# A change to a kernel

A Trainium2 kernel in raw Bass. Each change is traced through the code before it is run; then its result is given, and at the end why.

## The inputs

From the reference program:

~~~python
D_MODEL = 2048
BATCH = 1
SEQ = 256
DEPTH = 1
DEC_BATCH = 8
DEC_SEQ = 4
PAST_LEN = 1024
PAGE_SIZE = 128
HEAD_DIM = 128
A_GROUPS = ((128, 1), (512, 4), (2048, 16))
A_HPG = 2
A_HEADS = A_HPG * len(A_GROUPS)
A_QBLK = 128
B_HEADS = 4
B_BLOCK = 256
B_TOPK = 3
B_QBLK = 128
C_CHUNK = 128
C_GROUPS = 4
C_GROUP_DIM = 128
C_WIDTH = C_GROUPS * C_GROUP_DIM
D_WINDOWS = (2, 4, 8, 16)
D_GROUP_DIM = 128
D_WIDTH = len(D_WINDOWS) * D_GROUP_DIM
D_STATE = max(D_WINDOWS) - 1
D_FF = 5632
CONV_W = 3
REL_BUCKETS = 32
REL_MAX_EXACT = 16
REL_MAX_DIST = 2048
N_BIAS_HEADS = A_HEADS + B_HEADS
N_BRANCH = 4
EPS = 1e-6
NEG = -1e30
A_W = A_HEADS * HEAD_DIM
A_OUT = A_HPG * HEAD_DIM
B_W = B_HEADS * HEAD_DIM
OFF_AQ = 0
OFF_AK = OFF_AQ + A_W
OFF_AV = OFF_AK + A_W
OFF_BQ = OFF_AV + A_W
OFF_BK = OFF_BQ + B_W
OFF_BV = OFF_BK + B_W
OFF_C = OFF_BV + B_W
OFF_D = OFF_C + 2 * C_WIDTH
OFF_G = OFF_D + D_WIDTH
N_IN = OFF_G + N_BRANCH * D_MODEL
~~~

The reference program's inputs, by name, type and shape:

~~~text
x_prompt: float32 [1, 256, 2048]
x_sample: float32 [8, 4, 2048]
cache_win0: float32 [1, 8, 128, 2, 2, 128]
cache_win1: float32 [1, 8, 512, 2, 2, 128]
cache_win2: float32 [1, 8, 1024, 2, 2, 128]
cache_k: float32 [1, 80, 128, 4, 128]
cache_v: float32 [1, 80, 128, 4, 128]
page_table: int32 [8, 8]
state_pool: float32 [1, 8, 15, 512]
state_conv: float32 [1, 8, 2, 11264]
rel_bias_table: float32 [32, 10]
norm_mix_pre: float32 [1, 2048]
w_in: float32 [1, 2048, 13568]
c_ln_g: float32 [1, 512]
c_ws: float32 [1, 4, 128, 128]
c_bs: float32 [1, 4, 128]
d_w: float32 [1, 4, 128, 128]
d_scale: float32 [1, 512]
p_a: float32 [1, 256, 2048]
p_b: float32 [1, 512, 2048]
p_c: float32 [1, 512, 2048]
p_d: float32 [1, 512, 2048]
w_o: float32 [1, 2048, 2048]
norm_mix_post: float32 [1, 2048]
norm_ffn_pre: float32 [1, 2048]
w_up: float32 [1, 2048, 11264]
conv_w: float32 [1, 3, 11264]
conv_b: float32 [1, 11264]
w_down: float32 [1, 5632, 2048]
norm_ffn_post: float32 [1, 2048]
~~~

## The kernel

This version passes the check below. Parts that the changes do not touch are left out, as marked.

~~~python
from contextlib import ExitStack
import numpy as np
import concourse.bass as bass
from concourse import mybir
F32 = mybir.dt.float32
F32R = mybir.dt.float32r
I32 = mybir.dt.int32
ALU = mybir.AluOpType
ACT = mybir.ActivationFunctionType
AX = mybir.AxisListType
P = 128
D_MODEL, KC = 2048, 16
NP_TOK, NB, NT = 256, 8, 4
NS = NB * NT
TOK = NP_TOK + NS
DILATION = (1, 4, 16)
TAPS = 128
A_HEADS, B_HEADS, HPG = 6, 4, 2
N_HEADS = A_HEADS + B_HEADS
PAST, PAGE, NPG = 1024, 128, 8
WIN_LEN = (128, 512, 1024)
BLOCK_KEYS, N_BLOCKS = 256, 4
D_WIN = (2, 4, 8, 16)
HIST = 15
D_FF = 5632
FC = D_FF // P
SCALE = 128.0 ** -0.5
EPS = 1e-6
NEG = -1e30
Q_A, K_A, V_A, Q_B, K_B, V_B, U_C, V_C, X_D, N_MIX = 0, 6, 12, 18, 22, 26, 30, 34, 38, 42
OFF_G = N_MIX * P
O_CHUNK = (0, 2, 6, 10)
P_CHUNKS = (2, 4, 4, 4)
N_O = 14
SEG = 4
UNIT_COLS = 512
N_RAW, N_SPLIT = 4, 2
U_MIX = 44
U_GATE = U_MIX + 4 * 20
U_FFN = U_GATE + 16
XE = HIST + NP_TOK + NB * (HIST + NT)
XS = HIST + NP_TOK
HW = 2 + NP_TOK + NB * (2 + NT)
HS = 2 + NP_TOK
TAIL = 2 + NB * 2
class Count:
    def __init__(self, sem, known, key):
        self.sem, self.known, self.key = sem, known, key
        self.n, self.round = 0, None
    def step(self, name, by=1):
        self.n += by
        self.known[self.key, name] = (self.n, self.round)
        return by
    def begin(self, loop):
        self.start, self.round = self.n, loop
    def end(self, rounds):
        self.known[self.key, "per", self.round] = self.n - self.start
        self.n = self.start + rounds * (self.n - self.start)
        self.round = None
    def at(self, name, i=None, back=0):
        n, loop = self.known.get((self.key, name), (1, None))
        if loop is None:
            return n
        per = self.known.get((self.key, "per", loop), 0)
        n -= back * per
        assert n >= 0, (self.key, name)
        return n if i is None else i * per + n
def constants():
    def bucket(dist):
        n = np.maximum(dist, 0)
        big = 16 + (np.log(np.maximum(n, 1) / 16) / np.log(128.0) * 16).astype(np.int64)
        return np.where(n < 16, n, np.minimum(big, 31))
    def onehot(dist, ok):
        dist, ok = np.broadcast_arrays(np.asarray(dist), np.asarray(ok))
        rows = np.where(ok, bucket(dist), 32)
        return (rows[None] == np.arange(33).reshape((33,) + (1,) * rows.ndim)).astype(np.float32)
# ... lines 77 to 95 left out
    return {"c_prompt": prompt.reshape(33, 4 * 384), "c_sample": sample, "c_ramp": ramp,
            "c_spread": spread, "c_same": same, "c_rank": np.tile(np.arange(1, 5, dtype=np.float32), (16, 1))}
S_PAST, S_W0 = 0, PAST + 3
S_W1, S_W2 = S_W0 + 131, S_W0 + 259
S_CAUSAL = S_W2 + 64
S_SELF = S_CAUSAL + NT * NB * NS
S_ALL = S_SELF + NT * NB * NS
def build(nc, known, d, o, ctx):
    def sem(name):
        return ctx.enter_context(nc.semaphore(name))
    base = (nc.sbuf_base + 63) // 32 * 32
    CH = TOK * 4
    R_XN = base
    R_Z = R_XN + 2 * KC * CH
    R_RAW = R_Z + 49152
    R_SPLIT = R_RAW + N_RAW * 8192
    R_M = R_SPLIT + 2 * N_SPLIT * 8192
    R_VTOK = R_M + N_O * CH
    R_U = R_VTOK + 2 * 1280 * 4 + 256
    R_SMALL = R_M + 2 * KC * CH
    assert R_U + 10240 <= R_SMALL
    def sb(name, shape, dt, at):
        return nc.alloc_sbuf_tensor_at(name, shape, dt, offset=at)
    small = [R_SMALL]
    def keep(name, shape, dt=F32):
        n = 4
        for s in shape[1:]:
            n *= s
        at = small[0]
        small[0] += (n + 31) // 32 * 32
        return sb(name, shape, dt, at)
    xn_hi = sb("xn_hi", [P, KC, TOK], F32R, R_XN)
    xn_lo = sb("xn_lo", [P, KC, TOK], F32R, R_XN + KC * CH)
    Z = sb("Z", [P, N_MIX, TOK], F32, R_Z)
# ... lines 130 to 135 left out
    oh_prompt = sb("oh_prompt", [33, 4, 384], F32, R_Z + 3 * D_MODEL * 4 + KC * CH)
    x_T = sb("x_T", [P, KC, TOK], F32, R_M)
    prow = sb("prow", [88, 4, P], F32, R_M + KC * CH)
    nrow = sb("nrow", [72, P], F32, R_M + KC * CH + 2048)
    tabx = sb("tabx", [33, N_HEADS, P], F32, R_M + KC * CH + 2560)
    urow = sb("urow", [P, 4, 384], F32, R_U)
    U = sb("U", [P, N_HEADS, 256], F32, R_U)
# ... lines 143 to 148 left out
    dw = sb("dw", [P, 4, P], F32, R_RAW + 28928)
    Lp = sb("Lp", [P, 2, 768], F32, R_SPLIT)
    PTp = sb("PTp", [P, 2, 768], F32, R_SPLIT + 6144)
    k_tok = sb("k_tok", [P, 3, 1280], F32, R_SPLIT + 12288)
    ws_nat = sb("ws_nat", [P, 4, P], F32, R_SPLIT + 27648)
    ws_T = sb("ws_T", [P, 4, P], F32, R_SPLIT + 29696)
    v_tok = sb("v_tok", [P, 2, 1280], F32, R_VTOK)
    O = sb("O", [P, N_O, TOK], F32, R_M)
    oh_sample = sb("oh_sample", [33, S_ALL], F32, R_VTOK)
    QA = 176
    qpad_a = sb("qpad_a", [P, NB, QA], F32, R_VTOK + 13600)
    kv = [sb(f"kv{s}", [P, 4, 512], F32, R_Z + 8192 * s) for s in range(6)]
    bias_b = sb("bias_b", [16, PAST + NB * NS], F32, R_SPLIT)
    bias_a = sb("bias_a", [8, 320 + NB * 96], F32, R_SPLIT + 5120)
    kt_b = sb("kt_b", [P, 2, 512], F32, R_SPLIT + 9472)
    kt_a = sb("kt_a", [P, 4, 512], F32, R_SPLIT + 13568)
    L_b = sb("L_b", [16, PAST + NS], F32, R_SPLIT + 21760)
# ... lines 166 to 183 left out
    H = [sb(f"H{s}", [P, 4, HW], F32, R_M + 4896 * s) for s in range(2)]
# ... lines 185 to 195 left out
    stat = keep("stat", [P, 3, TOK])
    hist_rows = sb("hist_rows", [120, 512], F32, small[0])
    qpad_b = keep("qpad_b", [P, NB, 64])
    v_own = keep("v_own", [NS, 1280])
    z_own = keep("z_own", [P, 30, NS])
    tab = keep("tab", [33, N_HEADS])
    tab_t = keep("tab_t", [33, NT, N_HEADS, NT])
    tab_all = keep("tab_all", [33, N_HEADS, NT])
    pages = keep("pages", [1, NB * NPG], I32)
    ramp = keep("ramp", [P, 64])
    spread = keep("spread", [NT, NS])
    same = keep("same", [NS, NB])
    rank = keep("rank", [16, 4])
    bs = keep("bs", [1, 4, P])
# ... lines 210 to 219 left out
    NORM = {"mix_pre": 0, "mix_post": 16, "ffn_pre": 32, "ffn_post": 48, "c_ln": 64, "d_scale": 68}
    ps = nc.alloc_psum_tensor("ps", [P, 8, 512], F32)
    u_dram = nc.dram_tensor("u_dram", [N_HEADS, P, 384], F32)
    x_dram = nc.dram_tensor("x_dram", [P, KC, TOK], F32)
    def view(t, n_part, off, dims):
        a = t[:]
        return bass.AP(a.tensor, a.offset + off, [[a.ap[0][0], n_part]] + dims)
    pe = Count(sem("pe_done"), known, "pe")
    act = Count(sem("act_done"), known, "act")
    dve = Count(sem("dve_done"), known, "dve")
    pool = Count(sem("pool_done"), known, "pool")
    landed = {k: sem(f"landed_{k}") for k in
              ["prow", "nrow", "tab", "oh_prompt", "x", "u", "x_saved", "hist", "ws", "dw", "small", "pages",
               "oh_sample", "x_back", "crow"]}
    u_stored = [sem(f"u_stored{s}") for s in range(4)]
    w_landed = [sem(f"w_landed{s}") for s in range(N_RAW)]
    kv_landed = [sem(f"kv_landed{s}") for s in range(6)]
    win_landed = [[sem(f"win{w}_{x}_landed") for w in (1, 2, 0)] for x in ("keys", "values")]
    stored = sem("stored")
    copied = sem("copied")
    n_stored = [0]
# ... lines 241 to 243 left out
    q_put = sem("q_put")
# ... lines 245 to 253 left out
    def store(e, dst, src):
        n_stored[0] += 16
        e.dma_start(dst, src).then_inc(stored, 16)
    units = []
    for slot in range(HPG):
# ... lines 259 to 264 left out
    NU = len(units)
    def unit_no(u0, per, i, j):
        if isinstance(i, int):
            return u0 + per * i + j, (u0 + per * i + j) // N_RAW, j % N_RAW, j % N_SPLIT
        return i * per + (u0 + j), i * (per // N_RAW) + (u0 + j) // N_RAW, j % N_RAW, j % N_SPLIT
    def ffn_unit(i, j):
        if isinstance(i, int) and i == 0:
            return unit_no(U_FFN, 12, 0, j)
        return unit_no(U_FFN - 4, 12, i, j)
    def sample_steps(i, last):
        def name(x):
            return ("last", x) if last else x
        def at(count, x, back=0):
            if not last:
                return count.at(x, i, back=back)
            return count.at(x, NB - 2) if back else count.at(("last", x))
        return name, at
    @block.sync
    def _(sp):
        sp.dma_start(x_nat[:, 0:2, :], d["x_prompt"][0].rearrange("(m p) c -> p m c", p=P)).then_inc(landed["x"], 16)
        sp.dma_start(x_nat[0:NS, 2, :], d["x_sample"].rearrange("n t c -> (n t) c")).then_inc(landed["x"], 16)
        def load(no, src):
            u, _, slot, _ = no
            if not isinstance(u, int) or u >= N_RAW:
                need = u - (N_RAW - 1)
                if not isinstance(need, int):
                    need = sp.snap(sp.to_reg(need))
                    sp.wait_ge(landed["x"], 32)
                sp.wait_ge(lo_ready, need)
            sp.dma_start(w_raw[slot][:, 0:src.shape[1], 0:src.shape[2]], src).then_inc(w_landed[slot], 16)
        def rows(w, r0, k, c0, n=UNIT_COLS):
            return w[bass.ds(r0, k * P), bass.ds(c0, n)].rearrange("(k p) c -> p k c", p=P)
        w_in, w_up, w_down = d["w_in"][0], d["w_up"][0], d["w_down"][0]
        def mix_group(i, h, g):
            for j in range(4):
                load(unit_no(4, 8, i, 4 * h + j), rows(w_in, j * 512, SEG, g * UNIT_COLS))
        for j in range(4):
            load(unit_no(0, 8, 0, j), rows(w_in, j * 512, SEG, 0))
        for h in range(N_HEADS):
            sp.wait_ge(act.sem, act.at(("urow", h)))
            sp.dma_start(u_dram.ap()[h], urow[:, h % 4, :]).then_inc(u_stored[h % 4], 16)
        for s in range(4):
            sp.wait_ge(u_stored[s], 16 * len(range(s, N_HEADS, 4)))
        sp.dma_start(U[:, :, :], bass.AP(u_dram.ap().tensor, P - 1, [[383, P], [P * 384, N_HEADS], [1, 256]]))\
            .then_inc(landed["u"], 16)
        with sp.Fori(0, 4) as i:
            for h in range(2):
                mix_group(i, h, i * 2 + (1 + h))
        for j in range(4):
            load(unit_no(36, 8, 0, j), rows(w_in, j * 512, SEG, 9 * UNIT_COLS))
        for j in range(4):
            load(unit_no(40, 8, 0, j), rows(w_in, j * 512, SEG, 10 * UNIT_COLS, 256))
        def store(dst, src):
            n_stored[0] += 16
            sp.dma_start(dst, src).then_inc(stored, 16)
        for m in range(2):
            sp.wait_ge(act.sem, act.at(("k_tok", m)))
# ... lines 322 to 333 left out
        for g in range(3):
            L = WIN_LEN[g] + (NT if g == 2 else 0)
# ... lines 336 to 342 left out
        store(o[14][0].rearrange("n t c -> (n t) c"), vc_tok[0:NS, 2, :])
        sp.wait_ge(act.sem, act.at("xd_own"))
        store(o[7][0, 0], xd_rows[0:HIST, 0, :])
        for n in range(NB):
            store(o[15][0, n, HIST - NT:HIST], xd_rows[NT * n:NT * n + NT, 1, :])
        store(o[15][0, :, 0:HIST - NT], d["state_pool"][0, :, NT:HIST])
        sp.wait_ge(pe.sem, pe.at(("PV", NU - 1)))
        sp.wait_ge(dve.sem, dve.at(("P", NU - 1)))
        sp.wait_ge(pool.sem, pool.at("z_own"))
        sp.wait_ge(stored, n_stored[0])
        sp.dma_start(oh_sample[:, :], d["c_sample"]).then_inc(landed["oh_sample"], 16)
        sp.wait_ge(landed["pages"], 16)
        def page_loads(n, cache, half, slot):
            for q in range(4):
                page = sp.value_load(pages[0:1, bass.ds(n * NPG + (4 * half + q), 1)], min_val=0,
                                     max_val=cache.shape[0] - 1)
                sp.dma_start(kv[slot][:, q:q + 1, :], cache[bass.ds(page, 1)].rearrange("a p h e -> p a (h e)"))\
                    .then_inc(kv_landed[slot], 16)
        def window_loads(i, v):
            cols = slice(256 * v, 256 * v + 256)
            sp.dma_start(kv[2][:, :, cols], d["cache_win1"][0, bass.ds(i, 1), :, v]
                         .rearrange("a (p r) h e -> p (a r) (h e)", r=4)).then_inc(win_landed[v][0], 16)
            sp.dma_start(kv[3][0:64, :, cols], d["cache_win2"][0, bass.ds(i, 1), :, v]
                         .rearrange("a (p r) h e -> p (a r) (h e)", r=16)[:, 0:4, :]).then_inc(win_landed[v][1], 16)
            sp.dma_start(win0[:, cols], d["cache_win0"][0, bass.ds(i, 1), :, v].rearrange("a p h e -> p (a h e)"))\
                .then_inc(win_landed[v][2], 16)
        def next_keys(i, half):
            need = i * 8 + (4 * half + 4)
            if not isinstance(i, int):
                need = sp.snap(sp.to_reg(need))
                sp.wait_ge(landed["pages"], 16)
            sp.wait_ge(keys_turned, need)
            page_loads(i + 1, d["cache_k"][0], half, half)
        def sample_loads(i, first, last):
            def used(x):
                return pe.at(x, NB - 2) if last else pe.at(x, i, back=1)
            if not first:
                sp.wait_ge(pe.sem, used(("kTa", 3)))
            window_loads(i, 0)
            if not last:
                next_keys(i, 0)
            if not first:
                need = used("pv_b")
                if not last:
                    need = sp.snap(sp.to_reg(need))
                    sp.wait_ge(landed["pages"], 16)
                sp.wait_ge(pe.sem, need)
            for half in range(2):
                page_loads(i, d["cache_v"][0], half, 4 + half)
            if not first:
                sp.wait_ge(pe.sem, used("pv_a"))
            window_loads(i, 1)
            if not last:
                next_keys(i, 1)
        for half in range(2):
            page_loads(0, d["cache_k"][0], half, half)
        sample_loads(0, True, False)
        with sp.Fori(1, NB - 1) as i:
            sample_loads(i, False, False)
        sample_loads(NB - 1, False, True)
        with sp.Fori(0, 4) as i:
            for b in range(4):
                for j in range(4):
                    load(unit_no(U_MIX, 20, i, 5 * b + j),
                         rows(w_in, j * 512, SEG, i * UNIT_COLS + (OFF_G + b * D_MODEL)))
                load(unit_no(U_MIX, 20, i, 5 * b + 4), rows(d["p_" + "abcd"[b]][0], 0, P_CHUNKS[b], i * UNIT_COLS))
        with sp.Fori(0, 2) as i:
# ... lines 410 to 412 left out
        def up(i):
            for v in range(2):
                for j in range(4):
                    load(ffn_unit(i, 4 * v + j), rows(w_up, j * 512, SEG, i * UNIT_COLS + v * D_FF))
        def down(i):
            for j in range(4):
                load(ffn_unit(i, 8 + j if not (isinstance(i, int) and i == 11) else j),
                     rows(w_down, i * 512 - 512, SEG, j * UNIT_COLS))
# ... lines 421 to 435 left out
        for m in range(3):
# ... lines 437 to 440 left out
            else:
                store(o[1].rearrange("n t c -> (n t) c"), y_nat[0:NS, 2, :])
        sp.wait_ge(stored, n_stored[0])
        sp.wait_ge(copied, 16 * 16)
    @block.gpsimd
    def _(e):
        e.memset(ident[:, :], 0.0).then_inc(pool.sem, pool.step("ident0"))
        e.memset(ones[:, :], 1.0).then_inc(pool.sem, pool.step("ones"))
        e.wait_ge(pool.sem, pool.at("ident0"))
        e.affine_select(out=ident[:, :], in_=ident[:, :], compare_op=ALU.not_equal, fill=1.0, base=0,
                        pattern=[[-1, P]], channel_multiplier=1).then_inc(pool.sem, pool.step("ident"))
        e.wait_ge(pool.sem, pool.at("ident"))
        e.memset(tab[32:33, :], NEG).then_inc(pool.sem, pool.step("tab_neg"))
        e.wait_ge(pool.sem, pool.at("tab_neg"))
        e.memset(tab_t[:, :, :, :], 0.0).then_inc(pool.sem, pool.step("tab_t0"))
        e.wait_ge(lo_ready, U_MIX)
        e.wait_ge(z_copied, 11)
        e.memset(xe_a[:, :, 0:HIST], 0.0).then_inc(pool.sem, pool.step("xe0"))
        e.tensor_copy(xe_a[:, :, HIST:XS], Z[:, X_D:N_MIX, 0:NP_TOK]).then_inc(pool.sem, pool.step("xe1"))
        for c in range(4):
            e.tensor_copy(view(xe_a, P, c * XE + XS + HIST, [[HIST + NT, NB], [1, NT]]),
# ... lines 462 to 474 left out
        e.tensor_tensor(xe_a[:, 3, 15:XE], xe_b[:, 3, 15:XE], xe_b[:, 3, 7:XE - 8], ALU.add)\
            .then_inc(pool.sem, pool.step("s16"))
        e.wait_ge(act.sem, act.at("ws_T"))
        e.affine_select(out=ws_T[:, :, :], in_=ws_T[:, :, :], compare_op=ALU.is_ge, fill=0.0, base=0,
                        pattern=[[0, 4], [1, P]], channel_multiplier=-1).then_inc(pool.sem, pool.step("ws_T"))
        e.tensor_copy(z_own[:, :, :], Z[:, 0:30, NP_TOK:TOK]).then_inc(pool.sem, pool.step("z_own"))
        e.wait_ge(landed["oh_sample"], 16)
        e.memset(qpad_b[:, :, :], 0.0).then_inc(pool.sem, pool.step("qb0"))
        e.memset(qpad_a[:, :, :], 0.0).then_inc(pool.sem, pool.step("qa0"))
        e.memset(pt_a[:, :], 0.0).then_inc(pool.sem, pool.step("pt_a0"))
        e.wait_ge(pool.sem, pool.at("qa0"))
        for h in range(B_HEADS):
            e.tensor_copy(view(qpad_b, P, 20 * h, [[64, NB], [1, NT]]),
# ... lines 488 to 498 left out
        def sample_queries(i):
            if not isinstance(i, int):
                e.wait_ge(pe.sem, pe.at("own_b", i, back=1))
            e.tensor_copy(qs_b[:, :], view(qpad_b, P, i * 64, [[1, 64]])).then_inc(q_put, 1)
            if not isinstance(i, int):
                e.wait_ge(pe.sem, pe.at("s_a", i, back=1))
            e.tensor_copy(qs_a[:, :], view(qpad_a, P, i * QA, [[1, QA]])).then_inc(q_put, 1)
        sample_queries(0)
        with e.Fori(1, NB) as i:
# ... lines 508 to 527 left out
    def _(e):
        for name, dst, src in (
                ("nrow", nrow[0:16, :], d["norm_mix_pre"][0].rearrange("(c p) -> c p", p=P)),
                ("nrow", nrow[16:32, :], d["norm_mix_post"][0].rearrange("(c p) -> c p", p=P)),
                ("nrow", nrow[32:48, :], d["norm_ffn_pre"][0].rearrange("(c p) -> c p", p=P)),
                ("nrow", nrow[48:64, :], d["norm_ffn_post"][0].rearrange("(c p) -> c p", p=P)),
                ("nrow", nrow[64:68, :], d["c_ln_g"][0].rearrange("(c p) -> c p", p=P)),
                ("nrow", nrow[68:72, :], d["d_scale"][0].rearrange("(c p) -> c p", p=P)),
                ("tab", tab[0:32, :], d["rel_bias_table"]),
                ("prow", prow[:, 0:3, :], d["conv_w"][0].rearrange("w (c p) -> c w p", p=P)),
                ("prow", prow[:, 3, :], d["conv_b"][0].rearrange("(c p) -> c p", p=P)),
                ("oh_prompt", oh_prompt[:, :, :], d["c_prompt"].rearrange("b (g i) -> b g i", g=4)),
                ("pages", pages[:, :], d["page_table"].rearrange("n q -> (n q)").rearrange("(a m) -> a m", a=1)),
                ("small", bs[:, :, :], d["c_bs"]),
                ("small", ramp[:, :], d["c_ramp"].to_broadcast([P, 64])),
                ("small", spread[:, :], d["c_spread"]),
                ("small", same[:, :], d["c_same"]),
                ("small", rank[:, :], d["c_rank"])):
            e.dma_start(dst, src).then_inc(landed[name], 16)
        def hi(no, k=SEG, n=UNIT_COLS):
            u, r, slot, s = no
            e.wait_ge(w_landed[slot], r * 16 + 16)
            if not isinstance(u, int) or u >= N_SPLIT:
                e.wait_ge(unit_done, u - 1)
            e.activation(w_hi[s][:, 0:k, 0:n], w_raw[slot][:, 0:k, 0:n], ACT.Copy).then_inc(hi_ready, 1)
        def squares(tag, src, sq, q, ready):
            for s, v in ready:
                e.wait_ge(s, v)
            e.activation(sq[:, q], src[:, 4 * q:4 * q + 4, :], ACT.Square).then_inc(act.sem, act.step((tag, "sq", q)))
        def root(tag):
            e.wait_ge(dve.sem, dve.at((tag, "var")))
            e.activation(stat[:, 1, :], stat[:, 0, :], ACT.Sqrt).then_inc(act.sem, act.step((tag, "sd")))
        def norm_hi(tag, src, q):
            e.wait_ge(dve.sem, dve.at((tag, "w", 4 * q + 3)))
            e.activation(xn_hi[:, 4 * q:4 * q + 4, :], src[:, 4 * q:4 * q + 4, :], ACT.Copy)\
                .then_inc(act.sem, act.step((tag, "hi", q)))
        for c in range(1, KC, 2):
            e.wait_ge(pe.sem, pe.at(("xT", c)))
            e.activation(x_T[:, c, :], ps[:, 5, 0:TOK], ACT.Copy).then_inc(act.sem, act.step(("x_T", c)))
        e.wait_ge(dve.sem, dve.at(("x_T", KC - 2)))
        e.wait_ge(act.sem, act.at(("x_T", KC - 1)))
        e.dma_start(x_dram.ap(), x_T[:, :, :]).then_inc(landed["x_saved"], 16)
        for q in range(4):
            squares("mix_pre", x_T, sq_a, q, [])
        hi(unit_no(0, 8, 0, 0))
        root("mix_pre")
        hi(unit_no(0, 8, 0, 1))
        def bias_rows(h0, h1):
            for h in range(h0, h1):
                e.wait_ge(pe.sem, pe.at(("urow", h)))
                if h >= 4:
                    e.wait_ge(u_stored[h % 4], 16 * (h // 4))
                e.activation(urow[:, h % 4, :], ps[:, 4 + h % 3, 0:384], ACT.Copy)\
                    .then_inc(act.sem, act.step(("urow", h)))
        bias_rows(0, 2)
        norm_hi("mix_pre", xw, 0)
        bias_rows(2, 3)
        for q in range(1, 4):
            norm_hi("mix_pre", xw, q)
        bias_rows(3, 6)
        def z_out(g, side, n, done):
            e.wait_ge(unit_done, done)
            e.activation(Z[:, bass.ds(g * 4, n), :], ps[:, 4 * side:4 * side + n, 0:TOK], ACT.Copy).then_inc(z_copied, 1)
# ... lines 591 to 604 left out
                    z_out(8 + g, g, 4, 36 + 4 * g)
        z_out(10, 0, 2, U_MIX)
        e.wait_ge(unit_done, U_MIX)
        e.dma_start(ws_nat[:, :, :], d["c_ws"][0].rearrange("g t s -> t g s")).then_inc(landed["ws"], 16)
        e.wait_ge(lo_ready, U_MIX)
        e.dma_start(dw[:, :, :], d["d_w"][0].rearrange("g c e -> c g e")).then_inc(landed["dw"], 16)
        e.wait_ge(landed["u"], 16)
        e.dma_start(hist_rows[:, :], d["state_pool"][0].rearrange("n j c -> (n j) c")).then_inc(landed["hist"], 16)
        e.wait_ge(z_copied, 11)
        e.activation(Z[:, U_C:X_D, :], Z[:, U_C:X_D, :], ACT.Gelu_apprx_tanh).then_inc(act.sem, act.step("gelu"))
        for m in range(3):
            n = P if m < 2 else NS
            e.wait_ge(pe.sem, pe.at(("tok", 2 * m)))
# ... lines 618 to 628 left out
        e.activation(xd_rows[:, 1, :], ps[0:NS, 3, :], ACT.Copy).then_inc(act.sem, act.step("xd_own"))
        e.wait_ge(landed["x_saved"], 16)
        for c in range(4):
            e.wait_ge(pe.sem, pe.at(("dy", c)))
            e.activation(O[:, 10 + c, :], ps[:, (1, 2, 6, 7)[c], 0:TOK], ACT.Identity,
                         scale=gains[:, NORM["d_scale"] + c:NORM["d_scale"] + c + 1])\
                .then_inc(act.sem, act.step(("od", c)))
        def prompt_out(k):
            groups, oc, m = units[k]
            e.wait_ge(pe.sem, pe.at(("PV", k)))
            e.activation(O[:, oc, m * P:m * P + P], ps[:, 3 * (k % 2), 384:512], ACT.Copy)\
                .then_inc(act.sem, act.step(("O", k)))
# ... lines 641 to 651 left out
        def even_keys(n8, q):
            e.wait_ge(keys_turned, n8 + (q + 1))
            e.activation(kt_b[:, 0, :], ps[:, q % 3, :], ACT.Copy).then_inc(keys_even, 1)
# ... lines 655 to 735 left out
        def h_out(i, s, done):
            e.wait_ge(unit_done, done)
            e.wait_ge(conv_step, i * 24)
            e.wait_ge(tails_put, i * 6)
            e.wait_ge(pool.sem, pool.at(("H0", 1)))
            src = ps[:, 4 * s:4 * s + 4, :]
            e.activation(H[s][:, :, 2:HS], src[:, :, 0:NP_TOK], ACT.Copy).then_inc(h_copied, 1)
            e.activation(view(H[s], P, HS + 2, [[HW, 4], [NT + 2, NB], [1, NT]]),
                         view(ps, P, 2048 * s + NP_TOK, [[512, 4], [NT, NB], [1, NT]]), ACT.Copy).then_inc(h_copied, 1)
        def act_high(i):
            e.wait_ge(act_f, i)
            e.activation(act_hi[:, :, 0:NP_TOK], hc[0][:, :, 0:NP_TOK], ACT.Copy).then_inc(act_hi_ready, 1)
            e.activation(view(act_hi, P, NP_TOK, [[TOK, 4], [NT, NB], [1, NT]]),
                         view(hc[0], P, HS, [[HW, 4], [NT + 2, NB], [1, NT]]), ACT.Copy).then_inc(act_hi_ready, 1)
        def ffn_round(i):
            down = not isinstance(i, int) or i > 0
            u0 = ffn_unit(i, 0)[0]
            if not isinstance(i, int):
                hi(ffn_unit(i, 0))
                hi(ffn_unit(i, 1))
            if down:
                act_high(i)
            for j in range(2, 6):
                hi(ffn_unit(i, j))
            h_out(i, 0, u0 + 4)
            hi(ffn_unit(i, 6))
            hi(ffn_unit(i, 7))
            for j in (8, 9):
                hi(ffn_unit(i, j) if down else ffn_unit(1, j - 8))
# ... lines 765 to 796 left out
    def _(e):
        def lo(no, k=SEG, n=UNIT_COLS):
            u, _, slot, s = no
            e.wait_ge(hi_ready, u + 1)
            e.tensor_tensor(w_lo[s][:, 0:k, 0:n], w_raw[slot][:, 0:k, 0:n], w_hi[s][:, 0:k, 0:n].bitcast(F32),
                            ALU.subtract).then_inc(lo_ready, 1)
        def variance(tag, bank, n, name):
            e.wait_ge(pe.sem, pe.at(name))
            e.tensor_scalar(stat[:, 0, :], ps[:, bank, 0:TOK], 1.0 / n, EPS, ALU.mult, ALU.add)\
                .then_inc(dve.sem, dve.step((tag, "var")))
        def rstd(tag):
            e.wait_ge(act.sem, act.at((tag, "sd")))
            e.reciprocal(stat[:, 2, :], stat[:, 1, :]).then_inc(dve.sem, dve.step((tag, "rstd")))
            e.wait_ge(dve.sem, dve.at((tag, "rstd")))
        def scaled(tag, dst, src, q):
            g = NORM[tag]
            for c in range(4 * q, 4 * q + 4):
                e.scalar_tensor_tensor(out=dst[:, c, :], in0=src[:, c, :], scalar=gains[:, g + c:g + c + 1],
                                       in1=stat[:, 2, :], op0=ALU.mult, op1=ALU.mult)\
                    .then_inc(dve.sem, dve.step((tag, "w", c)))
        def norm_lo(tag, src, q):
            e.wait_ge(act.sem, act.at((tag, "hi", q)))
            e.tensor_tensor(xn_lo[:, 4 * q:4 * q + 4, :], src[:, 4 * q:4 * q + 4, :],
                            xn_hi[:, 4 * q:4 * q + 4, :].bitcast(F32), ALU.subtract)\
                .then_inc(dve.sem, dve.step((tag, "lo", q)))
        def norm(tag, dst, src, before):
            for q in (0, 1):
                scaled(tag, dst, src, q)
                before(q)
                norm_lo(tag, dst, q)
            for q in (2, 3):
                scaled(tag, dst, src, q)
            for q in (2, 3):
                norm_lo(tag, dst, q)
        for c in range(0, KC, 2):
            e.wait_ge(pe.sem, pe.at(("xT", c)))
            e.tensor_copy(x_T[:, c, :], ps[:, 4, 0:TOK]).then_inc(dve.sem, dve.step(("x_T", c)))
        e.wait_ge(landed["tab"], 16)
        e.wait_ge(pool.sem, pool.at("tab_t0"))
        e.tensor_copy(tabx[:, :, :], view(tab, 33, 0, [[1, N_HEADS], [0, P]])).then_inc(dve.sem, dve.step("tabx"))
        e.tensor_copy(view(tab_t, 33, 0, [[4, N_HEADS], [41, NT]]), view(tab, 33, 0, [[1, N_HEADS], [0, NT]]))\
            .then_inc(dve.sem, dve.step("tab_t"))
        e.tensor_copy(tab_all[:, :, :], view(tab, 33, 0, [[1, N_HEADS], [0, NT]]))\
            .then_inc(dve.sem, dve.step("tab_all"))
        e.wait_ge(pe.sem, pe.at("nrowT"))
        e.tensor_copy(gains[:, :], ps[:, 6, 0:72]).then_inc(dve.sem, dve.step("gains"))
        variance("mix_pre", 7, D_MODEL, ("mix_pre", "ss", 3))
        e.wait_ge(pe.sem, pe.at("prowT"))
        e.tensor_copy(conv[:, :, :], view(ps, P, 5 * 512, [[88, 4], [1, 88]])).then_inc(dve.sem, dve.step("conv"))
        rstd("mix_pre")
        e.wait_ge(act.sem, act.at(("x_T", KC - 1)))
        norm("mix_pre", xw, x_T, lambda q: lo(unit_no(0, 8, 0, q)))
        for j in range(2, 4):
            lo(unit_no(0, 8, 0, j))
        with e.Fori(0, 4) as i:
            for j in range(8):
                lo(unit_no(4, 8, i, j))
        for j in range(4):
            lo(unit_no(36, 8, 0, j))
        for j in range(4):
            lo(unit_no(40, 8, 0, j), n=256)
        e.wait_ge(pe.sem, pe.at("vsum"))
        e.wait_ge(lo_ready, U_MIX)
        e.scalar_tensor_tensor(out=vn[:, :, :], in0=view(ps, P, 6 * 512, [[0, 4], [1, TOK]]), scalar=-1.0 / 512,
                               in1=Z[:, V_C:X_D, :], op0=ALU.mult, op1=ALU.add).then_inc(dve.sem, dve.step("xc"))
        e.wait_ge(landed["x_saved"], 16)
        for m in range(3):
            e.wait_ge(pe.sem, pe.at(("tok", 2 * m + 1)))
# ... lines 865 to 918 left out
            e.wait_ge(pe.sem, pe.at(("S", k)))
# ... lines 920 to 928 left out
        def normalise(k):
            groups, oc, m = units[k]
            n = len(groups) * (m + 1) * P
            e.wait_ge(act.sem, act.at(("E", k)))
            e.reciprocal(col[:, 4 + k % 2:5 + k % 2], col[:, 2 + k % 2:3 + k % 2])\
                .then_inc(dve.sem, dve.step(("rs", k)))
            e.wait_ge(dve.sem, dve.at(("rs", k)))
            e.tensor_scalar(Lp[:, k % 2, 0:n], Lp[:, k % 2, 0:n], col[:, 4 + k % 2:5 + k % 2], None, ALU.mult)\
                .then_inc(dve.sem, dve.step(("P", k)))
# ... lines 938 to 955 left out
        def odd_keys(n8, q):
            e.wait_ge(keys_turned, n8 + (q + 1))
            e.tensor_copy(kt_b[:, 1, :], ps[:, q % 3, :]).then_inc(keys_odd, 1)
        def sample(i, last):
            name, at = sample_steps(i, last)
            def window_keys(b):
                n = 512 if b == 1 else 256
                e.wait_ge(pe.sem, at(pe, ("kTa", b)))
                e.tensor_copy(kt_a[:, b, 0:n], ps[:, (8 + b) % 3, 0:n]).then_inc(dve.sem, dve.step(name(("kt_a", b))))
            def then(ins, x):
                ins.then_inc(dve.sem, dve.step(name(x)))
                e.wait_ge(dve.sem, at(dve, x))
# ... lines 968 to 1097 left out
        def product(i):
            e.wait_ge(gelu_done, i)
            e.wait_ge(conv_step, i * 24)
            e.tensor_tensor(hc[0][:, :, 0:HW - 2], hc[0][:, :, 0:HW - 2], hc[1][:, :, 0:HW - 2], ALU.mult)\
                .then_inc(act_f, 1)
        def act_low(i):
            e.wait_ge(act_hi_ready, i * 2)
            e.tensor_tensor(act_lo[:, :, 0:NP_TOK], hc[0][:, :, 0:NP_TOK], act_hi[:, :, 0:NP_TOK].bitcast(F32),
                            ALU.subtract).then_inc(act_ready, 1)
            lo_own = view(act_lo, P, NP_TOK, [[TOK, 4], [NT, NB], [1, NT]])
            hi_own = act_hi[:, :, NP_TOK:TOK].rearrange("p c (n t) -> p c n t", t=NT).bitcast(F32)
            e.tensor_tensor(lo_own, view(hc[0], P, HS, [[HW, 4], [NT + 2, NB], [1, NT]]), hi_own,
                            ALU.subtract).then_inc(act_ready, 1)
        def y_add(i, j, no):
            e.wait_ge(unit_done, no[0] + 1)
            e.wait_ge(y_added, i * 4 + (j - 0))
            e.tensor_tensor(m_T[:, 4 * j:4 * j + 4, :], ps[:, 4 * (j % 2):4 * (j % 2) + 4, 0:TOK],
                            m_T[:, 4 * j:4 * j + 4, :], ALU.add).then_inc(y_added, 1)
        def ffn_round(i):
            fixed = isinstance(i, int)
            down, before = not fixed or i > 0, not fixed or i > 1
            if before:
                y_add(i - 1, 2, ffn_unit(i - 1, 10))
                lo(ffn_unit(i, 0))
                y_add(i - 1, 3, ffn_unit(i - 1, 11))
                lo(ffn_unit(i, 1))
            if down:
                product(i)
            lo(ffn_unit(i, 2))
            if down:
                act_low(i)
            for j in range(3, 7):
                lo(ffn_unit(i, j))
            conv_pair(i, 0, 0)
            lo(ffn_unit(i, 7))
# ... lines 1133 to 1177 left out
    def _(e):
        def turn(dst, src, n):
            return e.transpose(dst, src, ident[0:n, 0:n])
        def sums(tag, sq, q, bank):
            e.wait_ge(act.sem, act.at((tag, "sq", q)))
            for k in range(4):
                mm = e.matmul(ps[:, bank, 0:TOK], ones[:, :], sq[:, q, k, :], start=q == 0 and k == 0,
                              stop=q == 3 and k == 3)
            mm.then_inc(pe.sem, pe.step((tag, "ss", q)))
        def unit(no, x_hi, x_lo, k0, side, first, last, k=SEG, n=4):
            u, _, _, s = no
            e.wait_ge(lo_ready, u + 1)
            for r in range(k):
                for c in range(n):
                    dst = ps[:, 4 * side + c, 0:TOK]
                    cols = slice(c * P, c * P + P)
                    e.matmul(dst, w_hi[s][:, r, cols], x_hi[:, k0 + r, :], start=first and r == 0, stop=False)
                    e.matmul(dst, w_hi[s][:, r, cols], x_lo[:, k0 + r, :], start=False, stop=False)
                    mm = e.matmul(dst, w_lo[s][:, r, cols], x_hi[:, k0 + r, :], start=False,
                                  stop=last and r == k - 1)
            mm.then_inc(unit_done, 1)
# ... lines 1199 to 1208 left out
        def bias_rows(h0, h1):
            for h in range(h0, h1):
                if h >= 3:
                    e.wait_ge(act.sem, act.at(("urow", h - 3)))
                e.matmul(ps[:, 4 + h % 3, 0:384], tabx[:, h, :], oh_prompt[:, h // 2 if h < A_HEADS else 3, :],
                         start=True, stop=True).then_inc(pe.sem, pe.step(("urow", h)))
# ... lines 1215 to 1227 left out
        def group(nos, side, n=4):
            for j, no in enumerate(nos):
                unit(no, xn_hi, xn_lo, 4 * j, side, j == 0, j == 3, n=n)
# ... lines 1231 to 1234 left out
        e.wait_ge(act.sem, act.at(("urow", N_HEADS - 1)))
# ... lines 1236 to 1289 left out
        for m in range(3):
# ... lines 1291 to 1300 left out
            mm.then_inc(pe.sem, pe.step(("mix", m)))
        e.wait_ge(landed["dw"], 16)
        for c in range(4):
            e.wait_ge(dve.sem, dve.at(("pooled", c)))
            e.matmul(ps[:, (1, 2, 6, 7)[c], 0:TOK], dw[:, c, :], pooled[:, c, :], start=True, stop=True)\
                .then_inc(pe.sem, pe.step(("dy", c)))
        def logits(k):
            groups, oc, m = units[k]
            if k >= 2:
                e.wait_ge(act.sem, act.at(("O", k - 2)))
            for g, (qc, kc, _, _) in enumerate(groups):
                mm = e.matmul(ps[:, 3 * (k % 2) + g, 0:(m + 1) * P], Z[:, qc, m * P:m * P + P],
                              Z[:, kc, 0:(m + 1) * P], start=True, stop=True)
            mm.then_inc(pe.sem, pe.step(("S", k)))
# ... lines 1315 to 1321 left out
            e.wait_ge(dve.sem, dve.at(("P", k)))
# ... lines 1323 to 1327 left out
            e.wait_ge(act.sem, act.at(("pt", k)))
            for n, (g, b) in enumerate(blocks):
                v = groups[g][2]
                mm = e.matmul(ps[:, 3 * (k % 2), 384:512], v_tok[:, b, v * P:v * P + P],
                              PTp[:, k % 2, n * P:n * P + P], start=n == 0, stop=n == len(blocks) - 1)
            mm.then_inc(pe.sem, pe.step(("PV", k)))
        e.wait_ge(landed["oh_sample"], 16)
        e.wait_ge(act.sem, act.at(("O", NU - 1)))
        def head_rows(h0, nh, t=None):
            return view(tab_t, 33, t * 40 + h0 * 4, [[1, 4 * nh]]) if t is not None \
                else view(tab_all, 33, h0 * 4, [[1, 4 * nh]])
        def biased(dst, h0, nh, off, n, step):
            for t in range(NT):
                mm = e.matmul(dst, head_rows(h0, nh, t), oh_sample[:, off + step * t:off + step * t + n],
                              start=t == 0, stop=t == NT - 1)
            return mm
        for k in range(2):
            biased(ps[0:16, k, :], A_HEADS, 4, S_PAST + 3 + 512 * k, 512, -1).then_inc(pe.sem, pe.step(("bias_b", k)))
        biased(ps[0:8, 2, 0:128], 0, 2, S_W0 + 3, 128, -1)
        e.matmul(ps[0:8, 2, 128:256], head_rows(2, 2), oh_sample[:, S_W1:S_W1 + 128], start=True, stop=True)
        e.matmul(ps[0:8, 2, 256:320], head_rows(4, 2), oh_sample[:, S_W2:S_W2 + 64], start=True, stop=True)
        biased(ps[0:8, 3, 0:256], 0, 2, S_CAUSAL, 256, 256)
        biased(ps[0:8, 4, 0:256], 2, 2, S_SELF, 256, 256)
        biased(ps[0:8, 4, 256:512], 4, 2, S_SELF, 256, 256)
        biased(ps[0:16, 5, 0:256], A_HEADS, 4, S_CAUSAL, 256, 256).then_inc(pe.sem, pe.step("bias_a"))
        e.wait_ge(dve.sem, dve.at("bias"))
        def turn_keys(n, q, at):
            half, h = q // 4, q % 4
            if h == 0:
                e.wait_ge(kv_landed[half], n * 64 + 64)
            if q >= 3:
                e.wait_ge(keys_even if q % 2 else keys_odd, n * 4 + ((q - 3) // 2 + 1))
            elif at is not None:
                k = dve if q % 2 == 0 else act
                e.wait_ge(k.sem, at(k, ("kt_a", q + 1)))
            for pg in range(4):
                mm = turn(ps[:, q % 3, pg * P:pg * P + P], kv[half][:, pg, h * P:h * P + P], P)
            mm.then_inc(keys_turned, 1)
        def scores(n, q, at):
            half, h = q // 4, q % 4
            e.wait_ge(keys_odd if q % 2 else keys_even, n * 4 + (q // 2 + 1))
            if q == 0:
                e.wait_ge(q_put, n * 2 + 1)
                if at is not None:
                    e.wait_ge(dve.sem, at(dve, "L_b0"))
            e.matmul(ps[0:16, 4 + half, :], qs_b[:, 16 * h:16 * h + 16], kt_b[:, q % 2, :],
                     start=h == 0, stop=h == 3).then_inc(scored, 1)
        def keys(n, q0, q1, at):
            for q in range(q0, q1):
                turn_keys(n, q, at)
                if q:
                    scores(n, q - 1, at)
# ... lines 1380 to 1437 left out
            def value(x):
                return x if isinstance(x, int) else e.snap(e.to_reg(x))
# ... lines 1440 to 1527 left out
        def ffn_round(i):
            fixed = isinstance(i, int)
            for s in range(2):
                if not fixed or i > 0:
                    e.wait_ge(h_copied, i * 4 - 2 + 2 * s)
                    e.wait_ge(y_added, i * 4 - 1 + s)
                for j in range(4):
                    if fixed and i == 0 and s == 0:
                        e.wait_ge(dve.sem, dve.at(("ffn_pre", "lo", j)))
                    unit(ffn_unit(i, 4 * s + j), xn_hi, xn_lo, 4 * j, s, j == 0, j == 3)
            if not fixed or i > 0:
                down(i, 8)
        def down(i, j0):
            e.wait_ge(act_ready, i * 2)
            for j in range(4):
                if j < 2:
                    e.wait_ge(h_copied, i * 4 + (2 * j + 2) if j0 else 44)
                else:
                    e.wait_ge(y_added, i * 4 + (j - 1))
                unit(ffn_unit(i, j0 + j), act_hi, act_lo, 0, j % 2, True, True)
# ... lines 1548 to 1573 left out
_INS = ["x_prompt", "x_sample", "cache_win0", "cache_win1", "cache_win2", "cache_k", "cache_v", "page_table",
# ... lines 1575 to 1577 left out
_OUTS = [(1, 256, 2048), (8, 4, 2048), (1, 1, 128, 2, 2, 128), (1, 1, 256, 2, 2, 128), (1, 1, 256, 2, 2, 128),
# ... lines 1579 to 1581 left out
def kernel(**inputs):
# ... lines 1583 to 1587 left out
    for _ in range(2):
        nc = bacc.Bacc("TRN2", target_bir_lowering=False, num_devices=1, dynamic_dma_scratch_size=2048)
        d = {n: nc.dram_tensor(f"in_{n}", a.shape, mybir.dt.from_np(a.dtype), kind="ExternalInput").ap()
             for n, a in arrays.items()}
        o = [nc.dram_tensor(f"out_{i}", s, F32, kind="ExternalOutput").ap() for i, s in enumerate(_OUTS)]
# ... lines 1593 to 1597 left out
~~~

## The check

Each version is built for the chip and then run in the instruction-level simulator with its race detector on. The run must end, and the outputs must be finite and agree with the reference within bounds. A version can fail by a data race, a semaphore race, a deadlock, NaN or inf, wrong values, a read of memory that it has not written, or a refusal by the build. The simulator fills memory that was never written with NaN and refuses most reads of bytes that still belong to an earlier tile. The race detector takes semaphore waits and drains, with what follows from them, as order. Queue order serves between TensorE's matmuls and transposes, except in the row-tile case below; on another engine it does not order a compute instruction's write after an earlier compute instruction's read, whatever the distance. It also counts as data races, when nothing orders them, two engines on one PSUM bank and 32-partition quadrant, reads included; two matmuls from different row tiles of one tiling mode into one bank and quadrant; and two Pool instructions in which different Q7 cores both read or both write the same 16 partitions, the cores being counted from each operand's start partition. A wait on an engine's compute instruction covers its earlier compute instructions. Most reads of SBUF or PSUM bytes last written under another tensor's name are refused, padding included.

## Change 1, to the kernel above

~~~diff
--- before.py
+++ after.py
@@ -154,9 +154,10 @@
     ws_T = sb("ws_T", [P, 4, P], F32, R_SPLIT + 29696)
     v_tok = sb("v_tok", [P, 2, 1280], F32, R_VTOK)
     O = sb("O", [P, N_O, TOK], F32, R_M)
-    oh_sample = sb("oh_sample", [33, S_ALL], F32, R_VTOK)
+    oh_sample = sb("oh_sample", [65, S_ALL], F32, R_RAW)
+    oh_r = sb("oh_r", [65, S_ALL], F32R, R_RAW + (S_ALL * 4 + 31) // 32 * 32)
     QA = 176
-    qpad_a = sb("qpad_a", [P, NB, QA], F32, R_VTOK + 13600)
+    qpad_a = sb("qpad_a", [P, NB, QA], F32, R_RAW)
     kv = [sb(f"kv{s}", [P, 4, 512], F32, R_Z + 8192 * s) for s in range(6)]
     bias_b = sb("bias_b", [16, PAST + NB * NS], F32, R_SPLIT)
     bias_a = sb("bias_a", [8, 320 + NB * 96], F32, R_SPLIT + 5120)
@@ -199,8 +200,11 @@
     v_own = keep("v_own", [NS, 1280])
     z_own = keep("z_own", [P, 30, NS])
     tab = keep("tab", [33, N_HEADS])
-    tab_t = keep("tab_t", [33, NT, N_HEADS, NT])
-    tab_all = keep("tab_all", [33, N_HEADS, NT])
+    tab2 = keep("tab2", [65, N_HEADS])
+    tab_t = keep("tab_t", [65, NT, N_HEADS, NT])
+    tab_all = keep("tab_all", [65, N_HEADS, NT])
+    tabr_t = keep("tabr_t", [65, NT, N_HEADS, NT], F32R)
+    tabr_all = keep("tabr_all", [65, N_HEADS, NT], F32R)
     pages = keep("pages", [1, NB * NPG], I32)
     ramp = keep("ramp", [P, 64])
     spread = keep("spread", [NT, NS])
@@ -229,7 +233,7 @@
     dve = Count(sem("dve_done"), known, "dve")
     pool = Count(sem("pool_done"), known, "pool")
     landed = {k: sem(f"landed_{k}") for k in
-              ["prow", "nrow", "tab", "oh_prompt", "x", "u", "x_saved", "hist", "ws", "dw", "small", "pages",
+              ["prow", "nrow", "tab", "tab2", "oh_prompt", "x", "u", "x_saved", "hist", "ws", "dw", "small", "pages",
                "oh_sample", "x_back", "crow"]}
     u_stored = [sem(f"u_stored{s}") for s in range(4)]
     w_landed = [sem(f"w_landed{s}") for s in range(N_RAW)]
@@ -300,16 +304,13 @@
                 load(unit_no(4, 8, i, 4 * h + j), rows(w_in, j * 512, SEG, g * UNIT_COLS))
         for j in range(4):
             load(unit_no(0, 8, 0, j), rows(w_in, j * 512, SEG, 0))
-        for h in range(N_HEADS):
-            sp.wait_ge(act.sem, act.at(("urow", h)))
-            sp.dma_start(u_dram.ap()[h], urow[:, h % 4, :]).then_inc(u_stored[h % 4], 16)
+        with sp.Fori(0, 4) as i:
+            for h in range(2):
+                mix_group(i, h, i * 2 + (1 + h))
         for s in range(4):
             sp.wait_ge(u_stored[s], 16 * len(range(s, N_HEADS, 4)))
         sp.dma_start(U[:, :, :], bass.AP(u_dram.ap().tensor, P - 1, [[383, P], [P * 384, N_HEADS], [1, 256]]))\
             .then_inc(landed["u"], 16)
-        with sp.Fori(0, 4) as i:
-            for h in range(2):
-                mix_group(i, h, i * 2 + (1 + h))
         for j in range(4):
             load(unit_no(36, 8, 0, j), rows(w_in, j * 512, SEG, 9 * UNIT_COLS))
         for j in range(4):
@@ -346,11 +347,13 @@
         for n in range(NB):
             store(o[15][0, n, HIST - NT:HIST], xd_rows[NT * n:NT * n + NT, 1, :])
         store(o[15][0, :, 0:HIST - NT], d["state_pool"][0, :, NT:HIST])
+        sp.wait_ge(stored, n_stored[0])
+        sp.wait_ge(pe.sem, pe.at(("dy", 3)))
+        for row, dst, n in ((0, 0, 32), (0, 32, 32), (32, 64, 1)):
+            sp.dma_start(oh_sample[dst:dst + n, :], d["c_sample"][row:row + n, :]).then_inc(landed["oh_sample"], 16)
         sp.wait_ge(pe.sem, pe.at(("PV", NU - 1)))
         sp.wait_ge(dve.sem, dve.at(("P", NU - 1)))
         sp.wait_ge(pool.sem, pool.at("z_own"))
-        sp.wait_ge(stored, n_stored[0])
-        sp.dma_start(oh_sample[:, :], d["c_sample"]).then_inc(landed["oh_sample"], 16)
         sp.wait_ge(landed["pages"], 16)
         def page_loads(n, cache, half, slot):
             for q in range(4):
@@ -452,6 +455,8 @@
         e.wait_ge(pool.sem, pool.at("ident"))
         e.memset(tab[32:33, :], NEG).then_inc(pool.sem, pool.step("tab_neg"))
         e.wait_ge(pool.sem, pool.at("tab_neg"))
+        e.memset(tab2[64:65, :], NEG).then_inc(pool.sem, pool.step("tab2_neg"))
+        e.wait_ge(pool.sem, pool.at("tab2_neg"))
         e.memset(tab_t[:, :, :, :], 0.0).then_inc(pool.sem, pool.step("tab_t0"))
         e.wait_ge(lo_ready, U_MIX)
         e.wait_ge(z_copied, 11)
@@ -478,7 +483,9 @@
         e.affine_select(out=ws_T[:, :, :], in_=ws_T[:, :, :], compare_op=ALU.is_ge, fill=0.0, base=0,
                         pattern=[[0, 4], [1, P]], channel_multiplier=-1).then_inc(pool.sem, pool.step("ws_T"))
         e.tensor_copy(z_own[:, :, :], Z[:, 0:30, NP_TOK:TOK]).then_inc(pool.sem, pool.step("z_own"))
-        e.wait_ge(landed["oh_sample"], 16)
+        e.wait_ge(landed["oh_sample"], 48)
+        e.tensor_copy(oh_r[:, :], oh_sample[:, :]).then_inc(pool.sem, pool.step("oh_r"))
+        e.wait_ge(pool.sem, pool.at("oh_r"))
         e.memset(qpad_b[:, :, :], 0.0).then_inc(pool.sem, pool.step("qb0"))
         e.memset(qpad_a[:, :, :], 0.0).then_inc(pool.sem, pool.step("qa0"))
         e.memset(pt_a[:, :], 0.0).then_inc(pool.sem, pool.step("pt_a0"))
@@ -534,6 +541,8 @@
                 ("nrow", nrow[64:68, :], d["c_ln_g"][0].rearrange("(c p) -> c p", p=P)),
                 ("nrow", nrow[68:72, :], d["d_scale"][0].rearrange("(c p) -> c p", p=P)),
                 ("tab", tab[0:32, :], d["rel_bias_table"]),
+                ("tab2", tab2[0:32, :], d["rel_bias_table"]),
+                ("tab2", tab2[32:64, :], d["rel_bias_table"]),
                 ("prow", prow[:, 0:3, :], d["conv_w"][0].rearrange("w (c p) -> c w p", p=P)),
                 ("prow", prow[:, 3, :], d["conv_b"][0].rearrange("(c p) -> c p", p=P)),
                 ("oh_prompt", oh_prompt[:, :, :], d["c_prompt"].rearrange("b (g i) -> b g i", g=4)),
@@ -579,6 +588,9 @@
                     e.wait_ge(u_stored[h % 4], 16 * (h // 4))
                 e.activation(urow[:, h % 4, :], ps[:, 4 + h % 3, 0:384], ACT.Copy)\
                     .then_inc(act.sem, act.step(("urow", h)))
+            for h in range(h0, h1):
+                e.wait_ge(act.sem, act.at(("urow", h)))
+                e.dma_start(u_dram.ap()[h], urow[:, h % 4, :]).then_inc(u_stored[h % 4], 16)
         bias_rows(0, 2)
         norm_hi("mix_pre", xw, 0)
         bias_rows(2, 3)
@@ -608,7 +620,6 @@
         e.dma_start(ws_nat[:, :, :], d["c_ws"][0].rearrange("g t s -> t g s")).then_inc(landed["ws"], 16)
         e.wait_ge(lo_ready, U_MIX)
         e.dma_start(dw[:, :, :], d["d_w"][0].rearrange("g c e -> c g e")).then_inc(landed["dw"], 16)
-        e.wait_ge(landed["u"], 16)
         e.dma_start(hist_rows[:, :], d["state_pool"][0].rearrange("n j c -> (n j) c")).then_inc(landed["hist"], 16)
         e.wait_ge(z_copied, 11)
         e.activation(Z[:, U_C:X_D, :], Z[:, U_C:X_D, :], ACT.Gelu_apprx_tanh).then_inc(act.sem, act.step("gelu"))
@@ -753,9 +764,11 @@
             if not isinstance(i, int):
                 hi(ffn_unit(i, 0))
                 hi(ffn_unit(i, 1))
+            if isinstance(i, int):
+                hi(ffn_unit(i, 2))
             if down:
                 act_high(i)
-            for j in range(2, 6):
+            for j in range(3 if isinstance(i, int) else 2, 6):
                 hi(ffn_unit(i, j))
             h_out(i, 0, u0 + 4)
             hi(ffn_unit(i, 6))
@@ -832,12 +845,8 @@
             e.wait_ge(pe.sem, pe.at(("xT", c)))
             e.tensor_copy(x_T[:, c, :], ps[:, 4, 0:TOK]).then_inc(dve.sem, dve.step(("x_T", c)))
         e.wait_ge(landed["tab"], 16)
-        e.wait_ge(pool.sem, pool.at("tab_t0"))
+        e.wait_ge(pool.sem, pool.at("tab_neg"))
         e.tensor_copy(tabx[:, :, :], view(tab, 33, 0, [[1, N_HEADS], [0, P]])).then_inc(dve.sem, dve.step("tabx"))
-        e.tensor_copy(view(tab_t, 33, 0, [[4, N_HEADS], [41, NT]]), view(tab, 33, 0, [[1, N_HEADS], [0, NT]]))\
-            .then_inc(dve.sem, dve.step("tab_t"))
-        e.tensor_copy(tab_all[:, :, :], view(tab, 33, 0, [[1, N_HEADS], [0, NT]]))\
-            .then_inc(dve.sem, dve.step("tab_all"))
         e.wait_ge(pe.sem, pe.at("nrowT"))
         e.tensor_copy(gains[:, :], ps[:, 6, 0:72]).then_inc(dve.sem, dve.step("gains"))
         variance("mix_pre", 7, D_MODEL, ("mix_pre", "ss", 3))
@@ -848,6 +857,20 @@
         norm("mix_pre", xw, x_T, lambda q: lo(unit_no(0, 8, 0, q)))
         for j in range(2, 4):
             lo(unit_no(0, 8, 0, j))
+        e.wait_ge(landed["tab2"], 32)
+        e.wait_ge(pool.sem, pool.at("tab_t0"))
+        e.tensor_copy(view(tab_t, 65, 0, [[4, N_HEADS], [41, NT]]), view(tab2, 65, 0, [[1, N_HEADS], [0, NT]]))\
+            .then_inc(dve.sem, dve.step("tab_t"))
+        e.tensor_copy(tab_all[:, :, :], view(tab2, 65, 0, [[1, N_HEADS], [0, NT]]))\
+            .then_inc(dve.sem, dve.step("tab_all"))
+        e.wait_ge(dve.sem, dve.at("tab_all"))
+        e.tensor_copy(tabr_t[:, :, :, :], tab_t[:, :, :, :]).then_inc(dve.sem, dve.step("tabr_t0"))
+        e.tensor_copy(tabr_all[:, :, :], tab_all[:, :, :]).then_inc(dve.sem, dve.step("tabr_all0"))
+        e.wait_ge(dve.sem, dve.at("tabr_all0"))
+        e.tensor_tensor(tabr_t[32:64, :, :, :], tab_t[32:64, :, :, :], tabr_t[32:64, :, :, :].bitcast(F32),
+                        ALU.subtract).then_inc(dve.sem, dve.step("tabr_t"))
+        e.tensor_tensor(tabr_all[32:64, :, :], tab_all[32:64, :, :], tabr_all[32:64, :, :].bitcast(F32),
+                        ALU.subtract).then_inc(dve.sem, dve.step("tabr"))
         with e.Fori(0, 4) as i:
             for j in range(8):
                 lo(unit_no(4, 8, i, j))
@@ -1121,9 +1144,12 @@
                 lo(ffn_unit(i, 0))
                 y_add(i - 1, 3, ffn_unit(i - 1, 11))
                 lo(ffn_unit(i, 1))
+            if fixed:
+                lo(ffn_unit(i, 2))
             if down:
                 product(i)
-            lo(ffn_unit(i, 2))
+            if not fixed:
+                lo(ffn_unit(i, 2))
             if down:
                 act_low(i)
             for j in range(3, 7):
@@ -1331,21 +1357,22 @@
                 mm = e.matmul(ps[:, 3 * (k % 2), 384:512], v_tok[:, b, v * P:v * P + P],
                               PTp[:, k % 2, n * P:n * P + P], start=n == 0, stop=n == len(blocks) - 1)
             mm.then_inc(pe.sem, pe.step(("PV", k)))
-        e.wait_ge(landed["oh_sample"], 16)
+        e.wait_ge(pool.sem, pool.at("oh_r"))
+        e.wait_ge(dve.sem, dve.at("tabr"))
         e.wait_ge(act.sem, act.at(("O", NU - 1)))
         def head_rows(h0, nh, t=None):
-            return view(tab_t, 33, t * 40 + h0 * 4, [[1, 4 * nh]]) if t is not None \
-                else view(tab_all, 33, h0 * 4, [[1, 4 * nh]])
+            return view(tabr_t, 65, t * 40 + h0 * 4, [[1, 4 * nh]]) if t is not None \
+                else view(tabr_all, 65, h0 * 4, [[1, 4 * nh]])
         def biased(dst, h0, nh, off, n, step):
             for t in range(NT):
-                mm = e.matmul(dst, head_rows(h0, nh, t), oh_sample[:, off + step * t:off + step * t + n],
+                mm = e.matmul(dst, head_rows(h0, nh, t), oh_r[:, off + step * t:off + step * t + n],
                               start=t == 0, stop=t == NT - 1)
             return mm
         for k in range(2):
             biased(ps[0:16, k, :], A_HEADS, 4, S_PAST + 3 + 512 * k, 512, -1).then_inc(pe.sem, pe.step(("bias_b", k)))
         biased(ps[0:8, 2, 0:128], 0, 2, S_W0 + 3, 128, -1)
-        e.matmul(ps[0:8, 2, 128:256], head_rows(2, 2), oh_sample[:, S_W1:S_W1 + 128], start=True, stop=True)
-        e.matmul(ps[0:8, 2, 256:320], head_rows(4, 2), oh_sample[:, S_W2:S_W2 + 64], start=True, stop=True)
+        e.matmul(ps[0:8, 2, 128:256], head_rows(2, 2), oh_r[:, S_W1:S_W1 + 128], start=True, stop=True)
+        e.matmul(ps[0:8, 2, 256:320], head_rows(4, 2), oh_r[:, S_W2:S_W2 + 64], start=True, stop=True)
         biased(ps[0:8, 3, 0:256], 0, 2, S_CAUSAL, 256, 256)
         biased(ps[0:8, 4, 0:256], 2, 2, S_SELF, 256, 256)
         biased(ps[0:8, 4, 256:512], 4, 2, S_SELF, 256, 256)
~~~

### Trace

1. The hunks in order.
- Tiles: `oh_sample` grows to 65 partitions and moves to `R_RAW`. New `oh_r` (F32R) follows it, and `qpad_a` moves from `R_VTOK + 13600` to `R_RAW`.
- `keep`: `tab2`, `tabr_t` and `tabr_all` are new; `tab_t` and `tab_all` have 65 rows.
- New semaphore `landed["tab2"]`.
- SP: the `urow` stores leave SP, and the mix loads come before the U load.
- SP: three `oh_sample` DMAs follow `stored` and `("dy", 3)`; the PV, P and `z_own` waits stay behind them.
- Pool: `tab2[64:65]` memset, wait for 48, copy to `oh_r`.
- Activation: two `tab2` DMAs, `urow` stores, the `landed["u"]` wait removed, and `hi` of FFN unit 2 moved in fixed rounds.
- DVE: table building moved later, with high/low split; `lo` of FFN unit 2 moved in fixed rounds.
- PE: bias matmuls read `tabr_*` and `oh_r`.

2. Sizes at `R_RAW`. `S_W0` = 1027, `S_W1` = 1158, `S_W2` = 1286, `S_CAUSAL` = 1350, `S_SELF` = 2374, `S_ALL` = 3398. One row is 13592 bytes, so `oh_r` spans 13600 to 27192. `dw` begins at 28928, and the raw area is 32768 bytes. `qpad_a` is 8*176*4 = 5632 bytes, at 0 to 5632. It lies over `oh_sample` and not over `oh_r`. It also lies inside `w_raw[0]`, which spans 0 to 8192. The old place, `R_VTOK + 13600`, was outside the raw slots.

3. Who writes all 65 rows of each operand? The DMAs fill rows 0-31, 32-63 and 64 of `oh_sample`, 16 increments each, and Pool waits for 48. `tab2` rows 0-31 and 32-63 come by DMA (32 in all), and row 64 by `e.memset(tab2[64:65, :], NEG)`. DVE waits for both `landed["tab2"]` and `tab_t0`, which follows that memset. `tab_t` is zeroed by Pool before its diagonal blocks are written. All rows are written before they are read.

4. Arithmetic. Rows 0-31 of `tabr_*` hold the rounded value. Rows 32-63 become `tab - rounded`, while the one-hot repeats, so the product sums high and low parts. Row 64 carries the mask once. The subtraction's three operands all start at partition 32, and the destination is F32R as in `w_lo`. PE waits for `tabr`, the last such step, so the values agree.

5. Can the `urow` stores stall? In `bias_rows(0, 2)` heads 0 and 1 are copied, then stored after their own act waits. Head 2 is stored by the next call. `bias_rows(3, 6)` copies heads 3, 4 and 5; head 4 waits `u_stored[0]` ≥ 16, given by head 0, and head 5 waits on head 1. Both stores were issued in an earlier call. SP then waits for the full counts 48, 48, 32 and 32 before the U load. The later calls are left out. Loads ahead of that wait need only `lo_ready`, which does not need U. No cycle is printed.

6. Reads of the raw area before `oh_sample` lands: the `dw` matmuls end at `("dy", 3)`, which also follows the mix matmuls and waits for every `pooled`. The stores are covered by `stored`. `oh_sample` reads end with `oh_r`, and Pool waits for its own `oh_r` before the `qpad_a` memset. The start of the reuse closes there.

7. Pool now runs `qb0`, `qa0`, `pt_a0` and `sample_queries(0)` without PV(NU-1) behind it. `qpad_b` is 2048 bytes over `hist_rows`, whose consumers are partly left out. The addresses of `pt_a`, `qs_a` and `qs_b` are left out too, so no finding rests on them. The lines of the DVE reader of U are likewise left out, so no finding rests on the removed `landed["u"]` wait.

8. FFN order. In round 1, `hi(ffn_unit(1, 2))` waits `unit_done` of u-1, i.e. unit 0 of that round. That unit depends on `h_copied` and `y_added` from before, not on `act_high(1)`. DVE's `lo` of unit 2 needs `hi_ready` only from that instruction, and both queues moved it forward together. No printed wait closes a ring.

9. The end of `qpad_a`'s life. Does anything overwrite it while Pool still reads? Pool reads it in `e.tensor_copy(qs_a[:, :], view(qpad_a, P, i * QA, [[1, QA]])).then_inc(q_put, 1)` for i = 0 to 7. Sample 0 gives `q_put` 1 and 2; sample 3 gives 7 and 8; sample 7 gives 15 and 16. The last copy reads bytes 4928 to 5632 of `R_RAW`, gated by `s_a` of sample 6.

10. The next writer of these bytes is SP's gate loop. At i = 0, b = 0, j = 0, `unit_no(U_MIX, 20, i, 0)` gives unit 44, slot 0. The DMA writes `w_raw[0][:, 0:4, 0:512]`, all 8192 bytes. Its waits are `landed["x"]` ≥ 32 and `lo_ready` ≥ 41. DVE passed 44 before the sample phase, so neither wait orders anything in it.

11. Does SP's earlier order cover Pool's last copy? `sample_loads(NB - 1, False, True)` waits `kTa 3`, `pv_b` and `pv_a`, each through `pe.at(x, NB - 2)`, so of sample 6. It calls no `next_keys`. `page_loads` and `window_loads` add no wait. SP then enters the gate loop at once.

12. Could `pv_a` of sample 6 imply `q_put` = 16? The printed early use of the next sample's query is `scores`, with `q_put` ≥ n*2 + 1; for n = 7 that is 15, which covers `qs_b` of sample 7 only. The 16th increment is needed by `s_a` of sample 7. Per `sample_steps`, the last sample's steps carry `("last", x)` names, apart from those of samples up to NB-2, so `s_a` of sample 7 should come after `pv_a` of sample 6. PE's sample body is left out, so an extra wait there cannot be excluded. Pool waits for `s_a` of sample 6 before the copy, which is the opposite direction. The read and the DMA write are thus unordered on the printed lines.

13. Does queue or DMA behaviour help? SP and Pool are separate engines; the Trainium skill's "Trainium Architecture — The Big Picture" says engines run in parallel and synchronise only through semaphores. Unit 48, slot 0 again, waits for `lo_ready` 45, but that comes after unit 44 has overwritten the bytes. Before the change `qpad_a` was out of reach of these loads.

14. Weighing. The bias rewrite, its row writers and the new stores hold. The moved `qpad_a` shares bytes with `w_raw[0]`, and the first gate weight load has no wait for Pool's sample 7 copy. The race detector should report that pair. An earlier race through `pt_a` or `qs_*` would be of the same kind. The forecast is a data race between the unit 44 load and the last `qs_a` copy.

Verdict before the run: it fails with a data race (chance of passing: 14 in 100).

### Result

The version failed with a data race.

~~~text
RaceCondition: Single-core race (core 0)
WRITE(w_raw0_52) without proper synchronization with prior op READ(qpad_a_86) which is Pool instruction #57, but this WRITE is only synchronized with Pool instructions through #56. The current op is SDMA packets on HWDGE queue of SP (qSPDynamicHW) engines 0,1,2,3,4,5,6,7,8,9,10,11,12,13,14,15 (#301 on engine 0).
Prior Instruction I-1836 :  PL TensorCopy out=[dt.float32@qs_a_152_set:[[176, 128], [1, 176]]] in=[dt.float32@qpad_a_86_set:R[Pool_tmp_1841][[1408, 128], [1, 176]]]  update:S[q_put]++1
Current Instruction I-1246 :  SP DMACopy out=[dt.float32@w_raw0_52_set:[[2048, 128], [512, 4], [1, 512]], R64[SP_bcreg0_lo:SP_bcreg0_hi]] in=[dt.float32@in_w_in_set:R[SP_tmp_1244][[13568, 128], [1736704, 4], [1, 512]], R64[SP_bcreg0_lo:SP_bcreg0_hi]] queue=qSPDynamicHW mode=Copy oob_is_err=True cce_op=AluOpType.bypass single_packet=False ant_dge_precooked=True  update:S[w_landed0]+=16
~~~

## Trying a fix

Steps 9 to 13 found it: I-1246 is the unit 44 load into `w_raw0_52`, and I-1836, Pool #57, reads `qpad_a_86`; SP's waits reach only #56. SP needs `q_put` at `NB * 2` once before the gate loop, which keeps `qpad_a` in its new place.

~~~diff
--- before.py
+++ after.py
@@ -404,4 +404,5 @@
             sample_loads(i, False, False)
         sample_loads(NB - 1, False, True)
+        sp.wait_ge(q_put, NB * 2)
         with sp.Fori(0, 4) as i:
             for b in range(4):
~~~

Two increments for each of eight samples make 16, and the sixteenth belongs to the last `qs_a` copy, so the unit 44 load follows every read of `qpad_a`. All loads for sample 7 are issued before the wait, and the copy needs only sample 6's `s_a`, so no ring closes. A left-out increment of `q_put`, or a later hidden race from the moved FFN and table steps, remains the risk; a pass is more likely than not. Chance of passing: 80 in 100.

The patched version passed the check.

The run confirms that the added wait cures the race with every line of change 1 kept; the patched version was not run on a chip. Units 45 to 47, in slots clear of `qpad_a`, stand behind the wait too, since SP issues them after unit 44. The forecast's "the copy needs only sample 6's `s_a`" is too narrow, since `own_b` stands ahead in Pool's queue. No hunk was tested alone.

## Why change 1 failed

The rule that decides the case is the check's demand for an order, made by semaphore waits or drains and what follows from them, between a read on one engine and a later write from another queue. Before the change the address protected `qpad_a`: no raw slot covered it. The Trainium skill's "Trainium Architecture — The Big Picture" agrees that engines synchronise only through semaphores, so a chip could copy weights in place of queries; not run.

The trace in hindsight. The forecast was right, and steps 9 to 12 decided it. Step 12 rested partly on PE's left-out sample body. The result settles that doubt: no unseen wait ordered the copy. The order that stopped one Pool instruction short likely comes through `scores`, whose `q_put` count of 15 leaves out the 16th. The loop around `sample_queries` is also partly left out. The patched version passes, so the doubts of steps 5, 7 and 8 about the `urow` stores, `pt_a`, `qs_*`, the removed `landed["u"]` wait and the FFN order hide no fault that the check sees. Step 5 is too narrow where it says that the loads "need only `lo_ready`": the loads in the loop also wait for `landed["x"]`, which does not need U either, so its conclusion stands.

To carry over. When a buffer is moved onto a rotating load slot, check that the slot's next load is ordered, directly or through other waits, after every read of the buffer, those of the final loop trip included. Waits that look one sample back can stop one increment short.
